# A change to a kernel

A Trainium2 kernel in Tile. Each change is traced through the code before it is run; then its result is given, and at the end why.

## The inputs

From the reference program:

~~~python
D_MODEL = 1024
BATCH = 1
SEQ = 1024
DEPTH = 1
CHUNK = 64
Q_BLOCK = 128
SB_HEADS = 8
SB_HEAD_DIM = 64
SB_WIDTH = SB_HEADS * SB_HEAD_DIM
DA_HEADS = 4
DA_HEAD_DIM = 64
DA_V_DIM = 2 * DA_HEAD_DIM
DA_QK_WIDTH = DA_HEADS * 2 * DA_HEAD_DIM
DA_V_WIDTH = DA_HEADS * DA_V_DIM
D_FF = 2816
N_SUB = 3
EPS = 1e-6
NEG = -1e30
IN_SIZES = (SB_WIDTH, SB_WIDTH, SB_WIDTH, DA_QK_WIDTH, DA_QK_WIDTH, DA_V_WIDTH, D_MODEL, D_MODEL)
IN_WIDTH = sum(IN_SIZES)
IN_SPLITS = tuple(int(v) for v in np.cumsum(IN_SIZES)[:-1])
kernel_name = "hybrid_stickbreak_diffattn_macaron_block"
_drawn_inputs = setup_inputs
def setup_inputs(seed: int = 0) -> dict:
    key = jax.random.key(seed)
    ks = jax.random.split(key, 24)
    f32 = jnp.float32
    def dense(k, shape, fan_in):
        return jax.random.normal(k, shape, f32) * fan_in ** -0.5
    L, D, F = DEPTH, D_MODEL, D_FF
    return {
        "x": jax.random.normal(ks[0], (BATCH, SEQ, D), f32),
        "c": jax.random.normal(ks[1], (BATCH, D), f32),
        "w_ada": dense(ks[2], (L, D, N_SUB * 3 * D), D),
        "b_ada": 0.01 * jax.random.normal(ks[3], (L, N_SUB * 3 * D), f32),
        "norm_pre": 1.0 + 0.05 * jax.random.normal(ks[4], (L, N_SUB, D), f32),
        "norm_post": 1.0 + 0.05 * jax.random.normal(ks[5], (L, N_SUB, D), f32),
        "ffn1_w_gate": dense(ks[6], (L, D, F), D),
        "ffn1_w_up": dense(ks[7], (L, D, F), D),
        "ffn1_w_down": dense(ks[8], (L, F, D), F),
        "w_in": dense(ks[9], (L, D, IN_WIDTH), D),
        "da_lambda_q1": 0.1 * jax.random.normal(ks[10], (L, DA_HEAD_DIM), f32),
        "da_lambda_k1": 0.1 * jax.random.normal(ks[11], (L, DA_HEAD_DIM), f32),
        "da_lambda_q2": 0.1 * jax.random.normal(ks[12], (L, DA_HEAD_DIM), f32),
        "da_lambda_k2": 0.1 * jax.random.normal(ks[13], (L, DA_HEAD_DIM), f32),
        "da_subln": 1.0 + 0.05 * jax.random.normal(ks[14], (L, DA_V_DIM), f32),
        "w_branch_sb": dense(ks[15], (L, SB_WIDTH, D), SB_WIDTH),
        "w_branch_da": dense(ks[16], (L, DA_V_WIDTH, D), DA_V_WIDTH),
        "w_out": dense(ks[17], (L, D, D), D),
        "ffn2_w_gate": dense(ks[18], (L, D, F), D),
        "ffn2_w_up": dense(ks[19], (L, D, F), D),
        "ffn2_w_down": dense(ks[20], (L, F, D), F),
    }
def setup_inputs(seed=0):
    import zlib
    import numpy as np
    out = dict(_drawn_inputs(seed))
    spreads = {}
    factors = {'b_ada': 3.752,
     'da_lambda_q1': 198.08,
     'da_subln': 3.326,
     'da_lambda_q2': 40.2,
     'da_lambda_k2': 8.0}
    for name, (base, spread) in spreads.items():
        noise = np.random.default_rng([zlib.crc32(name.encode()), seed]).standard_normal(out[name].shape)
        drawn = base * np.exp(spread * noise) if base else spread * noise
        out[name] = __import__('jax').numpy.asarray(drawn.astype(out[name].dtype))
    for name, factor in factors.items():
        out[name] = (out[name] * factor).astype(out[name].dtype)
    return out
~~~

## The kernel

This version passes the check below. Parts that the changes do not touch are left out, as marked.

~~~python
import math
from contextlib import ExitStack
import numpy as np
import concourse.bacc as bacc
import concourse.bass as bass
import concourse.tile as tile
from concourse import mybir
from concourse.bass_utils import run_bass_kernel_spmd
from concourse.masks import make_identity
F32 = mybir.dt.float32
F32R = mybir.dt.float32r
BF16 = mybir.dt.bfloat16
AF = mybir.ActivationFunctionType
ALU = mybir.AluOpType
PSUM = bass.MemoryType.PSUM
DRAM = bass.MemoryType.DRAM
P = 128
D = 1024
S = 1024
NK = D // P
NT = S // P
HALF = 512
DFF = 2816
NFF = DFF // P
EPS = 1e-6
NEG = -1e30
DA_HEADS = 4
HD = 64
LAMBDA_INIT = 0.8 - 0.6 * math.exp(-0.3 * 0)
NPAIR = NFF // 2
ROWS = 4
QT = 13
NFIRST = 3
STEPS = ((6, 8, 10), (0, 3, 6, 9), (1, 3, 5, 7), (2, 6, 9), (2, 5, 8), (4, 6, 8))
STG = 6
SB = 6
EXP_LN_TABLE = 6
SCALE = 1.0 / math.sqrt(HD)
def build(ctx, tc, A, out):
    nc = tc.nc
    V, ACT, PE, POOL, SP = nc.vector, nc.scalar, nc.tensor, nc.gpsimd, nc.sync
    const = ctx.enter_context(tc.tile_pool(name="const", bufs=1))
    dram = ctx.enter_context(tc.tile_pool(name="dram", bufs=1, space=DRAM))
    upool = ctx.enter_context(tc.tile_pool(name="upool", bufs=1))
    wpool = ctx.enter_context(tc.tile_pool(name="wpool", bufs=1))
    extra = {}
    mpool = ctx.enter_context(tc.tile_pool(name="mpool", bufs=1))
    ident = const.tile([P, P], F32, name="ident")
    make_identity(nc, ident)
    ones = const.tile([P, P], F32, name="ones")
    V.memset(ones, 1.0)
    colsT = const.tile([P, 128], F32, name="colsT")
    badaT, npreT, npostT = colsT[:, :72], colsT[:, 72:96], colsT[:, 96:120]
    few = const.tile([P, 24], F32, name="few")
    eps, lnb, warm = (few[:, n:n + 1] for n in range(3))
    V.memset(eps, EPS)
    V.memset(lnb, -32.0 * math.log(2.0))
    const.tile([P, 24], F32, name="spare")
    h_dram = [dram.tile([NT, P, D], F32, name=f"h_dram{i}") for i in range(2)]
    def bank_bufs(tag):
        return {"bufs": 6} if tag == "pa" else {}
    c_dram = dram.tile([1, D], F32, name="c_dram")
    def mod_sum(w, c, col, add, scale=1.0):
        return V.tensor_tensor_reduce(out=w, in0=w, in1=c, scale=scale, scalar=add, op0=ALU.mult, op1=ALU.add, accum_out=col)
    def mod_col(mp, j, c, add, scale=None, t=None):
        if t is None:
            t = const.tile([P, NK], F32, name=f"modcol{j}")
        for k in range(NK):
            w = mp.tile([P, D], F32, name="wada", tag="row", bufs=ROWS - 1)
            SP.dma_start(w, A["wada"][j * NK + k])
            mod_sum(w, c, t[:, k:k + 1], add[:, k:k + 1], 1.0 if scale is None else scale[:, k:k + 1])
            yield
        return t
    def pre_cols(i):
        return badaT[:, (3 * i + 1) * NK:(3 * i + 2) * NK], npreT[:, i * NK:(i + 1) * NK]
    def post_cols(i):
        return badaT[:, (3 * i + 2) * NK:(3 * i + 3) * NK], npostT[:, i * NK:(i + 1) * NK]
    def prepare_pre(i):
        add, scale = pre_cols(i)
        return V.scalar_tensor_tensor(add, add, 1.0, scale, ALU.add, ALU.mult)
    def prepare_cols():
        for i in range(3):
            if i > 0:
                prepare_pre(i)
            add, scale = post_cols(i)
            V.tensor_scalar_mul(scale, scale, 1.0 if i == 1 else 0.5)
            V.tensor_mul(add, add, scale)
    def silu_c(mp):
        c = mp.tile([P, D], F32, name="csil", tag="csil")
        SP.dma_start(c, c_dram.broadcast_to([P, D]))
        return c
    def mods(mp, i, c):
        b = yield from mod_col(mp, 3 * i, c, badaT[:, 3 * i * NK:(3 * i + 1) * NK])
        a = yield from mod_col(mp, 3 * i + 1, c, *pre_cols(i))
        ab[i] = a, b
    def mod_gate(mp, i, c):
        wide = mp.tile([P, 32], F32, name=f"gcol{i}", tag="gcol", bufs=1)
        V.memset(wide, 0.0)
        yield from mod_col(mp, 3 * i + 2, c, *post_cols(i), t=wide[:, :NK])
        turned = mp.tile([P, 32], F32, name=f"grow{i}", tag="growT", bufs=1)
        V.transpose(turned, wide)
        row = dram.tile([1, D], F32, name=f"g_dram{i}")
        for b in range(4):
            SP.dma_start(row.rearrange("o (k b c) -> b (o k) c", b=4, c=32)[b], turned[32 * b:32 * b + NK])
        gates[i] = row.broadcast_to([P, D])
    ab, gates = {}, {}
    after = []
    started = []
    made = []
    def split(src, pool=None, tag="ws", bufs=4, eng=V):
        raw = wpool.tile([P, D], F32, name="raw", tag="raw", bufs=2)
        SP.dma_start(raw, src)
        h = (pool or wpool).tile([P, D], F32R, name="wsH", tag=tag + "H", bufs=bufs)
        l = (pool or wpool).tile([P, D], F32R, name="wsL", tag=tag + "L", bufs=bufs)
        made[:] = ACT.copy(h, raw).ins, eng.tensor_sub(l, raw, h.bitcast(F32)).ins
        return h, l
    def rstd_of(src, parts=1):
        junk = mpool.tile([P, D + 64], BF16, name="junk", tag="junk", bufs=1)
        ss = mpool.tile([P, 2], F32, name="ss", tag="ss", bufs=4)
# ... lines 120 to 124 left out
        sq = mpool.tile([P, 1], F32, name="sq", tag="sq", bufs=4)
        ACT.activation(sq, ss[:, 0:1], AF.Sqrt, bias=eps)
        r = mpool.tile([P, 1], F32, name="rs", tag="rs", bufs=4)
        V.reciprocal(r, sq)
        return r
    def u_tile(c, k, half):
        pool = upool if half == 0 else extra["u1"]
        return pool.tile([P, HALF], F32R, name=f"u{c}{k}_{half}", tag=f"u{c}{k}_{half}")
    U, kept = {}, {}
    def pre_norm(src, eng=V):
        r = rstd_of(src)
        if eng is ACT:
            ACT.mul(src, src, r)
        else:
            eng.tensor_scalar_mul(src, src, r)
    def modulate(mp, ps, k, half, ab, mtag="u32", bufs=3, eng=V):
        a, b = ab
        u32 = mp.tile([P, HALF], F32, name="u32", tag=mtag, bufs=bufs)
        ACT.activation(u32, ps, AF.Identity, bias=b[:, k:k + 1], scale=a[:, k:k + 1])
        H, L = u_tile("H", k, half), u_tile("L", k, half)
        V.tensor_copy(H, u32)
        eng.tensor_sub(L, u32, H.bitcast(F32))
        U[k, half] = (H, L)
    def transposed(psum, hn, k, half, tag):
        ps = psum.tile([P, HALF], F32, name="tps", tag=tag, **bank_bufs(tag))
        for q in range(4):
            PE.transpose(ps[:, q * P:(q + 1) * P], hn[4 * half + q][:, k * P:(k + 1) * P], ident)
        return ps
    def transpose_half(mp, psum, hn, half, ab, ks=range(NK), tag="gu", **kw):
        for k in ks:
            modulate(mp, transposed(psum, hn, k, half, tag), k, half, ab, **kw)
            yield
    def mm3(ps, pairs):
        n = len(pairs)
        for i, ((aH, aL), (bH, bL)) in enumerate(pairs):
            PE.matmul(ps, aH, bH, start=i == 0, stop=False)
            PE.matmul(ps, aH, bL, start=False, stop=False)
            PE.matmul(ps, aL, bH, start=False, stop=i == n - 1)
    def wproj(ps, w, half):
        H, L = w
        mm3(ps, [((H[:, k * P:(k + 1) * P], L[:, k * P:(k + 1) * P]), U[k, half]) for k in range(NK)])
    def rstds(pool, srcs):
        n = len(srcs)
        ss = pool.tile([P, 4], F32, name="ss4", tag="ss4", bufs=2)
        for j, src in enumerate(srcs):
            junk = mpool.tile([P, D + 64], BF16, name="junk", tag="junk", bufs=1)
            ACT.activation(junk[:, :D], src, AF.Square, scale=1.0 / 32.0, accum_out=ss[:, j:j + 1])
            yield
        sq = pool.tile([P, 4], F32, name="sq4", tag="sq4", bufs=2)
        ACT.activation(sq[:, :n], ss[:, :n], AF.Sqrt, bias=eps)
        r = pool.tile([P, 4], F32, name="rs4", tag="rs4", bufs=2)
        V.reciprocal(r[:, :n], sq[:, :n])
        return r
    def post_norm_tile(y, g, res, dst, parts=1, tail=False):
        r = rstd_of(y, parts)
        cuts = [slice(0, HALF), slice(HALF, D)] if tail else [slice(0, D)]
        for c in cuts:
            V.scalar_tensor_tensor(y[:, c], y[:, c], r, g[:, c], ALU.mult, ALU.mult)
        for c in cuts:
            V.tensor_add(y[:, c], y[:, c], res[:, c])
            SP.dma_start(dst[:, c], y[:, c])
    def halves(pool, src, tag, bufs, w=HALF, eng=V):
        h = pool.tile([P, w], F32R, name=tag + "H", tag=tag + "H", bufs=bufs)
        l = pool.tile([P, w], F32R, name=tag + "L", tag=tag + "L", bufs=bufs)
        n = src.shape[1]
        h, l = h[:, :n], l[:, :n]
        ACT.copy(h, src)
        eng.tensor_sub(l, src, h.bitcast(F32))
        return h, l
    def take_first(hn, q):
        return V.tensor_sub(hn[q][:, :HALF], hn[4 + q][:, :HALF], hn[q][:, :HALF])
    def half1_blocks(pools, fp, psum, hn, abi, tag, taken=None):
        a, b = abi
        def operands(pool, names):
            for n in names:
                TB[n] = [[pool.tile([P, HALF], F32R, name=f"{n}{hl}", tag=f"{n}{hl}", bufs=4) for _ in range(4)] for hl in "HL"]
# ... lines 201 to 204 left out
        def tile(n):
            return fp.tile([P, HALF], F32, name=n, tag="q", bufs=QT)
        def put(n, j, t):
            h, l = TB[n]
            h, l = h[j], l[j]
            ACT.copy(h, t)
            V.tensor_sub(l, t, h.bitcast(F32))
        def block(n, k, half, scale, bias, tag):
            t = tile(n)
            ACT.activation(t, transposed(psum, hn, k, half, tag), AF.Identity, bias=bias, scale=scale)
            return t
        b22, t2, early = [], [], set()
        for j in range(4):
# ... lines 218 to 223 left out
            if j in kept:
                V.tensor_sub(t2[j], kept.pop(j), t2[j])
                early.add(j)
            yield
        yield
# ... lines 229 to 231 left out
        for j in range(4):
# ... lines 233 to 236 left out
            put("T4", j, t2[j])
# ... lines 238 to 243 left out
    TB = {}
    def first_half(n, j):
        return U[j, 0] if n == "B11" else U[j + 4, 0]
    def product(ps, w, bs, first, blocks=range(4)):
        H, L = w
        for k in blocks:
            ks = slice(k * P, (k + 1) * P)
            bH, bL = bs(k)
            PE.matmul(ps, H[:, ks], bH, start=first and k == 0, stop=False, skip_group_check=not first)
            PE.matmul(ps, H[:, ks], bL, start=False, stop=False, skip_group_check=not first)
            PE.matmul(ps, L[:, ks], bH, start=False, stop=k == 3, skip_group_check=not first)
    class Matrix:
        def __init__(self, fp, psum, src, gate):
            self.fp, self.psum, self.src, self.gate = fp, psum, src, gate
            self.c, self.w, self.parts = {}, None, None
        def load(self, raw=None, **kw):
            wH, wL = self.raw_halves(self.src[:, 0:2], raw, **kw)
            self.w = {"A11": (wH[:, :HALF], wL[:, :HALF]), "A12": (wH[:, HALF:], wL[:, HALF:])}
        def raw_halves(self, src, raw, **kw):
            if raw is None:
                raw = wpool.tile([P, 2, HALF], F32, name="raw", tag="raw", bufs=2)
                SP.dma_start(raw, src)
            self.r1 = raw
            return halves(wpool, raw.rearrange("p a b -> p (a b)"), "ws", 4, D, **kw)
        def sums(self, late, again, tag="s"):
            r1 = self.r1
            if again:
                pool, t = (wpool, "raw") if tag == "s" else (late, "r0")
                r1 = pool.tile([P, 2, HALF], F32, name="raw", tag=t, bufs=2)
                SP.dma_start(r1, self.src[:, 0:2])
            r2 = self.r2 = self.fp.tile([P, 2, HALF], F32, name="raw2", tag="raw2", bufs=2)
            SP.dma_start(r2, self.src[:, 2:4])
            s21 = late.tile([P, 2, HALF], F32, name="s21", tag=tag, bufs=4)
            self.s34 = s34 = late.tile([P, 2, HALF], F32, name="s34", tag=tag, bufs=4)
            V.tensor_add(s21[:, 1], r2[:, 0], r2[:, 1])
            V.tensor_sub(s21[:, 0], s21[:, 1], r1[:, 0])
            H = wpool.tile([P, D], F32R, name="wsH", tag="wsH", bufs=4)
            L = wpool.tile([P, D], F32R, name="wsL", tag="wsL", bufs=4)
# ... lines 282 to 290 left out
        def sums34(self):
            H, L = halves(wpool, self.s34.rearrange("p a b -> p (a b)"), "ws", 4, D)
            self.w["S3"], self.w["S4"] = (H[:, :HALF], L[:, :HALF]), (H[:, HALF:], L[:, HALF:])
        def last(self):
            self.w["A22"] = halves(wpool, self.r2[:, 1], "ws", 4, D)
        def q(self):
            return self.fp.tile([P, HALF], F32, name="q", tag="q", bufs=QT)
        def out(self, n, src):
            if self.gate is None:
                t = src if n != "C21" else self.q()
                ACT.activation(t, src, AF.Silu)
            else:
                t = self.gate.c[n]
                V.tensor_mul(t, src, t)
            self.c[n] = t
        def start_parts(self):
            self.bank = self.psum.tile([P, HALF], F32, name="bank", tag="pa", bufs=6)
            for k in range(4):
                product(self.bank, self.w["A11"], lambda k: first_half("B11", k), True, (k,))
                if k == 3 and not self.held:
                    self.copy11()
                yield
            tag, bufs = self.second
            b = self.psum.tile([P, HALF], F32, name="bank2", tag=tag, bufs=bufs)
            for k in range(4):
                product(b, self.w["A12"], lambda k: first_half("B21", k), True, (k,))
                if k < 3:
                    yield
            if self.c11 is None:
                self.copy11()
            V.tensor_add(self.c11, b, self.c11)
            self.out("C11", self.c11)
        def copy11(self):
            self.c11 = self.q()
            return ACT.copy(self.c11, self.bank)
        second, held, c11 = ("pb", 1), False, None
        def part(self, n=1):
            if self.parts is None:
                if self.w is None:
                    self.load()
                self.parts = self.start_parts()
            for _ in range(n):
                next(self.parts, None)
        def start(self):
            self.part(8)
        def p6(self):
            product(self.bank, self.w["S2"], block_of("T2"), False)
            self.c12 = self.q()
            ACT.copy(self.c12, self.bank)
        def p5(self):
            self.b = self.psum.tile([P, HALF], F32, name="bank2", tag="pb", bufs=1)
            product(self.b, self.w["S1"], block_of("T1"), True)
            self.c22 = self.q()
            self.copied = ACT.copy(self.c22, self.b)
        def p7(self):
            product(self.bank, self.w["S3"], block_of("T3"), False)
            self.added = V.tensor_add(self.c22, self.bank, self.c22)
            self.out("C22", self.c22)
        def p3(self):
            product(self.b, self.w["S4"], block_of("B22"), False)
            V.tensor_add(self.c12, self.b, self.c12)
            self.out("C12", self.c12)
        def p4(self):
            product(self.bank, self.w["A22"], block_of("T4"), False)
            self.out("C21", self.bank)
    def block_of(n):
        H, L = TB[n]
        return lambda k: (H[k], L[k])
    def rest(late, m, between=None):
        m.sums(late, False)
        m.sums34()
        m.last()
        if between is not None:
            between()
        m.p6()
        m.p5()
        m.p7()
        m.p3()
        m.p4()
    def rest_first(late, ms, done):
# ... lines 371 to 382 left out
        for i in range(2, len(ms)):
# ... lines 384 to 388 left out
            if nxt is not None:
                with tc.issue_after(m.copied.ins), tc.issue_after(m.added.ins):
                    nxt.sums(late, True)
            m.p3()
# ... lines 393 to 398 left out
    def hidden(late, c, hs, hd):
        a11, a12, a21, a22 = hs["C11"], hs["C21"], hs["C12"], hs["C22"]
        s21 = late.tile([P, 2, HALF], F32, name="s21", tag="s", bufs=4)
        s34 = late.tile([P, 2, HALF], F32, name="s34", tag="s", bufs=4)
# ... lines 403 to 406 left out
        for n, t in (("A11", a11), ("A12", a12), ("A22", a22)):
            hd[n, c] = dram.tile([P, HALF], F32, name=f"hd_{n}_{c}_{len(hd)}")
# ... lines 409 to 411 left out
    def store_queue(c):
        return POOL if c == NPAIR - 1 else SP
    def both(hd, n0, n1, c, t):
        d = dram.tile([P, 2, HALF], F32, name=f"d_{n0}_{c}")
        hd[n0, c], hd[n1, c] = d[:, 0], d[:, 1]
        store_queue(c).dma_start(d, t)
    def down_sums(fp, late, src, c, hd):
        r1 = wpool.tile([P, 2, HALF], F32, name="raw", tag="raw", bufs=2)
        SP.dma_start(r1, src[:, 0:2])
        r2 = fp.tile([P, 2, HALF], F32, name="raw2", tag="raw2", bufs=2)
        SP.dma_start(r2, src[:, 2:4])
        t21 = late.tile([P, 2, HALF], F32, name="t21", tag="s", bufs=4)
        t34 = late.tile([P, 2, HALF], F32, name="t34", tag="s", bufs=4)
# ... lines 425 to 430 left out
    def ffn(wg, wu, wd, start, pending, steps_fn, per_pair, steps2_fn, i, res_src, dst):
        hd = {}
        with tc.tile_pool(name="ffa", bufs=1, side="left", reuse_waits="tile") as fp, \
                tc.tile_pool(name="ffa_ps", bufs=1, space=PSUM, reuse_waits="tile") as psum:
            mats = {}
            def pair(c):
                g = Matrix(fp, psum, A[wg][c], None)
                mats[c] = g, Matrix(fp, psum, A[wu][c], g)
                return mats[c]
            first = [m for c in range(NFIRST) for m in pair(c)]
            start(fp, psum, first)
            with tc.tile_pool(name="fft", bufs=1, side="left", reuse_waits="tile") as tp, ExitStack() as more:
                pools = [tp]
                later = pending(pools, fp, psum, tag="y")
                for n, m in enumerate(first):
                    m.start()
                    if n:
                        next(later)
                with tc.tile_pool(name="ffs", bufs=1, side="left", reuse_waits="tile") as sp:
                    for m in first[:2]:
                        m.sums(sp, True, "s0")
                    for m in first[:2]:
                        m.sums34()
                pools.append(more.enter_context(tc.tile_pool(name="fft2", bufs=1, side="left", reuse_waits="tile")))
                next(later)
                for m in first[:2]:
                    m.p6()
                first[0].p5()
                for _ in later:
                    pass
                yp.close()
                with tc.tile_pool(name="late", bufs=1, side="right", reuse_waits="tile") as late:
                    steps = steps_fn(late)
                    def follow(n):
                        if n % 2 and n // 2 < NFIRST - 1:
                            hidden(late, n // 2, mats[n // 2][1].c, hd)
                        if n > 1:
                            if n % 2 == 0:
                                down_sums(fp, late, A[wd][n // 2 - 1], n // 2 - 1, hd)
                            for _ in range((per_pair(n // 2) + n % 2) // 2):
                                next(steps, None)
                    rest_first(late, first, follow)
                    for c in range(NFIRST, NPAIR):
                        for second, m in enumerate(pair(c)):
                            if second:
                                down_sums(fp, late, A[wd][c], c, hd)
                            m.start()
                            def between(m=m, c=c):
                                with tc.issue_after(m.summed.ins):
                                    hidden(late, c - 1, mats[c - 1][1].c, hd)
                                    if c == NFIRST + 1:
                                        down_sums(fp, late, A[wd][NFIRST - 1], NFIRST - 1, hd)
                            rest(late, m, None if second else between)
                        for _ in range(per_pair(c)):
                            next(steps, None)
                    hidden(late, NPAIR - 1, mats[NPAIR - 1][1].c, hd)
                    for _ in steps:
                        pass
        open_y()
        with tc.tile_pool(name="ffb0", bufs=1, side="left", reuse_waits="tile") as np_, \
                tc.tile_pool(name="ffb", bufs=1, side="left", reuse_waits="tile") as fp, \
                tc.tile_pool(name="nrm", bufs=1, side="left", reuse_waits="tile") as nrm, \
                tc.tile_pool(name="ffb_ps", bufs=4, space=PSUM, reuse_waits="tile") as psum:
            grow = np_.tile([P, D], F32, name="grow", tag="grow")
# ... lines 495 to 499 left out
            B = {"B11": 0, "B21": 2, "B22": 3}
            loads = []
            after[:] = [loads]
            def raw(n, c, cols=slice(0, HALF)):
                t = fp.tile([P, HALF], F32, name="stg", tag="stg", bufs=STG)[:, cols]
                loads.append(SP.dma_start(t, (A[wd][c][:, B[n]] if n in B else hd[n, c])[:, cols]))
                return t
            def mm(ps, s, t, ts, first, last, check, part=(0, 1, 2)):
                (sH, sL), (tH, tL) = s, t
                for n, (a, b) in enumerate(((sH, tH), (sH, tL), (sL, tH))):
                    if n in part:
                        PE.matmul(ps, a[:, ts], b, start=first and n == 0, stop=last and n == 2, skip_group_check=not check)
            copies = []
            y = [y_tile(t) for t in range(NT)]
            d0, d1 = slice(0, HALF), slice(HALF, D)
            banks = {}
            def finish(t):
                res = np_.tile([P, D], F32, name="res", tag="res", bufs=res_bufs)
                SP.dma_start(res, res_src(t))
                tail = i == 2 and t >= NT - 2
                post_norm_tile(y[t], grow, res, dst(t), 2 if tail else 1, tail)
                if i + 1 in ab:
                    pre_norm(y[t])
            def finish_all(ts):
                res, late = {}, []
                def load_res(t):
                    res[t] = np_.tile([P, D], F32, name="res", tag="res", bufs=res_bufs)
                    SP.dma_start(res[t], res_src(t))
                def moved():
                    with tc.issue_after(loads[-1].ins):
                        while late:
                            late.pop(0)()
# ... lines 532 to 553 left out
            for p, (sn, tn, bk) in enumerate((("A11", "B11", "A"), ("A12", "B21", "B"), ("S2", "T2", "A"), ("S1", "T1", "B"),
                                              ("S4", "B22", "B"), ("S3", "T3", "A"), ("A22", "T4", "A"))):
                if p in (0, 1, 3):
                    banks[bk] = [psum.tile([P, HALF], F32, name="bank" + bk, tag="p" + bk) for _ in range(4)]
# ... lines 558 to 574 left out
                        def block(c, s, t, ms=range(4), **kw):
                            for m in ms:
                                mm(bank[m], s, t, slice(m * P, (m + 1) * P), fresh and c == 0, c == NPAIR - 1, fresh, **kw)
# ... lines 578 to 651 left out
    def open_y():
        ypool[:] = [yp.enter_context(tc.tile_pool(name="ypool", bufs=1, side="right", reuse_waits="tile"))]
    def y_tile(t):
        return ypool[0].tile([P, D], F32, name=f"y{t}", tag=f"y{t}")
    open_y()
    xt = []
    def load_x(t):
        xt.append(y_tile(t))
        SP.dma_start(xt[t], A["x"][t * P:(t + 1) * P, :])
    def start0(fp, psum, mats):
        with tc.tile_pool(name="ff0", bufs=1, side="left", reuse_waits="tile") as sp:
            start0_(sp, fp, psum, mats)
    def start0_(sp, fp, psum, mats):
        ccol = sp.tile([P, NK], F32, name="ccol", tag="ccol")
# ... lines 666 to 669 left out
        SP.dma_start(colsT, A["colsT"])
        with tc.issue_after(silu.ins):
            ACT.activation(warm, eps, AF.Sqrt)
        queued = {}
        def queue(engine, f, *args, **kw):
            with tc.issue_after(queued[engine]) if engine in queued else ExitStack():
                i = f(*args, **kw)
            queued[engine] = i.ins
            return i
        def on_v(f, *args, **kw):
            return queue("V", f, *args, **kw)
        def on_a(f, *args, **kw):
            return queue("A", f, *args, **kw)
        c = sp.tile([P, D], F32, name="csil", tag="csil")
        spread = []
        for h in range(2):
            ps = psum.tile([P, HALF], F32, name="cps", tag="pa", bufs=6)
# ... lines 687 to 689 left out
        acol = const.tile([P, NK], F32, name="acol0")
        bcol = const.tile([P, NK], F32, name="bcol0")
        ab[0] = acol, bcol
        rows, raws = {}, {}
        def load_row(j):
            rows[j] = sp.tile([P, D], F32, name="w0", tag="row", bufs=10)
            SP.dma_start(rows[j], A["wada"][j])
        def load_raw(i):
            raws[i] = sp.tile([P, 2, HALF], F32, name="raw0", tag="raw0", bufs=4)
            SP.dma_start(raws[i], mats[i].src[:, 0:2])
        for k in range(5):
            if k == 4:
# ... lines 702 to 706 left out
        def shift(k):
            return on_v(mod_sum, rows[k], c, bcol[:, k:k + 1], badaT[:, k:k + 1])
        def scale(k):
            add, mul = pre_cols(0)
            return on_v(mod_sum, rows[NK + k], c, acol[:, k:k + 1], add[:, k:k + 1], mul[:, k:k + 1])
        ss = sp.tile([P, NT], F32, name="ss8", tag="ss8")
        sq = sp.tile([P, NT], F32, name="sq8", tag="sq8")
        rs = sp.tile([P, NT], F32, name="rs8", tag="rs8")
        def square(t):
            junk = mpool.tile([P, D + 64], BF16, name="junk", tag="junk", bufs=1)
            on_a(ACT.activation, junk[:, :D], xt[t], AF.Square, scale=1.0 / 32.0, accum_out=ss[:, t:t + 1])
        def root(t0, t1):
            on_a(ACT.activation, sq[:, t0:t1], ss[:, t0:t1], AF.Sqrt, bias=eps)
        def inverse(t0, t1):
            on_v(V.reciprocal, rs[:, t0:t1], sq[:, t0:t1])
        def normed(t, engine):
            if engine is ACT:
                on_a(ACT.mul, xt[t], xt[t], rs[:, t:t + 1])
            else:
                on_v(V.tensor_scalar_mul, xt[t], xt[t], rs[:, t:t + 1])
        def weights(m, raw):
            H, L = (wpool.tile([P, D], F32R, name="ws" + n, tag="ws" + n, bufs=4) for n in "HL")
            m.r1 = raw
            m.w = {n: (H[:, i * HALF:(i + 1) * HALF], L[:, i * HALF:(i + 1) * HALF]) for i, n in enumerate(("A11", "A12"))}
            flat = raw.rearrange("p a b -> p (a b)")
            on_a(ACT.copy, H, flat)
            return lambda: on_v(V.tensor_sub, L, flat, H.bitcast(F32))
        for m in mats[1:3]:
            m.second = "pa", 6
        for m in mats[:4]:
            m.held = True
        for t in range(4):
            square(t)
# ... lines 740 to 747 left out
            else:
                normed(t, ACT)
        low = weights(mats[0], raws[0])
        shift(0)
        scale(0)
        ps = transposed(psum, xt, 0, 0, "y")
        for k in range(NK):
            pool, tag, bufs = (sp, "u32", 3) if k < 4 else (fp, "q", QT)
            u32 = pool.tile([P, HALF], F32, name="u32", tag=tag, bufs=bufs)
            on_a(ACT.activation, u32, ps, AF.Identity, bias=bcol[:, k:k + 1], scale=acol[:, k:k + 1])
            if k + 1 < NK:
                ps = transposed(psum, xt, k + 1, 0, "y")
            H, L = u_tile("H", k, 0), u_tile("L", k, 0)
            on_a(ACT.copy, H, u32)
            if k in (2, 3, 4):
                square(k + 2)
            if k == 6:
                root(4, 7)
            for m in {5: mats[:2], 6: mats[2:3]}.get(k, ()):
                on_a(m.copy11)
            if k == 7:
                inverse(4, 7)
# ... lines 770 to 782 left out
            if k < 2:
                low = weights(mats[k + 1], raws[k + 1])
            U[k, 0] = H, L
            if k >= 4:
# ... lines 787 to 794 left out
            if k == 3:
                load_raw(3)
            for i, m in enumerate(mats[:3]):
                if k < 4 and i <= k:
                    m.part(k + 1 if i == k else 1)
# ... lines 800 to 802 left out
        normed(7, V)
        low = weights(mats[3], raws[3])
        for q in (1, 2, 3, 0):
            on_v(take_first, xt, q)
        low()
        mats[3].part(4)
        started.append(queued["V"])
        SP.dma_start(c_dram, c[0:1, :])
    def start_half(fp, psum, mats):
        pass
    def pending0(pools, fp, psum, tag):
        return half1_blocks(pools, fp, psum, xt, ab[0], tag, xt)
    def steps1(mp):
        with tc.issue_after(started[0]):
            prepare_cols()
        c = silu_c(mp)
        yield from mod_gate(mp, 0, c)
        yield from mods(mp, 1, c)
        yield from mod_gate(mp, 1, c)
    def steps1b(mp):
        yield from mods(mp, 2, silu_c(mp))
    def steps2(mp):
        yield from mod_gate(mp, 2, silu_c(mp))
    def no_steps(mp):
        yield
# ... lines 828 to 832 left out
def mixer(e):
# ... lines 834 to 837 left out
    tc, nc, A, wpool, dram, U = n.tc, n.nc, n.A, n.wpool, n.dram, n.U
    V, ACT, PE, POOL, SP = nc.vector, nc.scalar, nc.tensor, nc.gpsimd, nc.sync
    split, mm3, wproj, ident = n.split, n.mm3, n.wproj, n.ident
    g_d = dram.tile([2, NK, P, S], F32, name="g_d")
    y_d = dram.tile([2, 2, 2, P, 2, HALF], F32, name="y_d")
    stack0, stack = ExitStack(), ExitStack()
    n.extra["u1"] = stack0.enter_context(tc.tile_pool(name="u1", bufs=1, side="left", reuse_waits="tile"))
    with tc.tile_pool(name="mixa", bufs=1, side="left", reuse_waits="tile") as pa, \
            tc.tile_pool(name="mix_ps", bufs=2, space=PSUM, reuse_waits="tile") as psum, stack:
        lo, hi = slice(0, HD), slice(HD, P)
        class Job:
            def __init__(self, srcs):
                self.srcs = srcs
                self.order = (0, 1)
                self.w = None
                self.it = None
            def load(self):
                if self.w is None:
                    self.w = [split(s) for s in self.srcs]
            def step(self):
                if self.it is None:
                    self.load()
                    self.it = self.run()
                return next(self.it, self) is not self
            def product(self, ps, pairs):
                n = len(pairs)
                for i, ((aH, aL), (bH, bL)) in enumerate(pairs):
                    PE.matmul(ps, aH, bH, start=i == 0, stop=False)
                    yield
                    PE.matmul(ps, aH, bL, start=False, stop=False)
                    yield
                    PE.matmul(ps, aL, bH, start=False, stop=i == n - 1)
                    if i < n - 1:
                        yield
            def columns(self, half):
                ps = psum.tile([P, HALF], F32, name="pps", tag="gu")
                H, L = self.w[0]
                yield from self.product(ps, [((H[:, k * P:(k + 1) * P], L[:, k * P:(k + 1) * P]), U[k, half]) for k in range(NK)])
                return ps
            def run(self):
                for half in self.order:
                    yield from self.half(half)
                    yield
        class QJob(Job):
            def __init__(self, block, scale):
                super().__init__([A["win"][block]])
                self.scale = scale
            def half(self, half):
                if half == 0:
                    self.out = pa.tile([P, 2, S], F32R, name="q", tag="q", bufs=2)
                q = self.out
                sl = slice(half * HALF, (half + 1) * HALF)
                ps = yield from self.columns(half)
                for i, (rh, rl) in enumerate(((lo, hi), (hi, lo))):
                    ACT.mul(q[rh, i, sl], ps[rh], self.scale)
                    V.scalar_tensor_tensor(q[rl, i, sl], ps[rh], self.scale, q[rh, i, sl].bitcast(F32), ALU.mult, ALU.subtract)
        class KJob(Job):
            def __init__(self, block):
                super().__init__([A["win"][block]])
            def half(self, half):
                if half == 0:
                    self.out = (pa.tile([P, 2, S], F32R, name="kd", tag="kd", bufs=2),
                                pa.tile([P, 2, S], F32R, name="kl", tag="kl", bufs=2))
                kd, kl = self.out
                sl = slice(half * HALF, (half + 1) * HALF)
                ps = yield from self.columns(half)
                for i, (rh, rl) in enumerate(((lo, hi), (hi, lo))):
                    ACT.copy(kd[rh, i, sl], ps[rh])
                    V.tensor_sub(kl[rh, i, sl], ps[rh], kd[rh, i, sl].bitcast(F32))
                    POOL.tensor_copy(kd[rl, i, sl], kd[rh, i, sl])
                    POOL.tensor_copy(kl[rl, i, sl], kl[rh, i, sl])
        class GateJob(Job):
            def __init__(self, gi, c):
                super().__init__([A["win"][24 + gi * 8 + c]])
                self.dst = g_d[gi, c]
            def half(self, half):
                ps = yield from self.columns(half)
                gt = pa.tile([P, HALF], F32, name="gt", tag="gt", bufs=2)
                ACT.copy(gt, ps)
                SP.dma_start(self.dst[:, half * HALF:(half + 1) * HALF], gt)
        class VJob(Job):
            def __init__(self, branch, c):
                super().__init__([A["wv"][branch, c, kh] for kh in range(2)])
                self.sb = branch == 0
            def half(self, half):
                if half == 0:
                    self.out = pa.tile([P, NT, 4, 2, HD] if self.sb else [P, NT, 2, 256], F32R, name="v", tag="v")
                v = self.out
                for t in range(4 * half, 4 * half + 4):
                    ts = slice((t % 4) * P, (t % 4 + 1) * P)
                    ps = psum.tile([P, HALF], F32, name="vps", tag="z", bufs=3)[:, :256]
# ... lines 929 to 936 left out
                    H, L = (v[:, t, :, 0], v[:, t, :, 1]) if self.sb else (v[:, t, 0], v[:, t, 1])
# ... lines 938 to 947 left out
        def advance(n):
            if n > 0 and keep[0]:
                with tc.issue_after(last_pe[0].ins):
                    advance_(n)
            else:
                advance_(n)
        def advance_(n):
            for _ in range(n):
                while jobs:
                    for j in jobs[:2]:
                        j.load()
                    if jobs[0].step():
                        done[0] += 1
                        break
                    jobs.pop(0)
        def qk(q, k, i, qb, c0, c1):
            z = psum.tile([P, HALF], F32, name="z", tag="z", bufs=3)[:, :c1 - c0]
            qs = slice(qb * P, (qb + 1) * P)
            kd, kl = k
            PE.matmul(z, q[:, i, qs], kd[:, i, c0:c1], start=True, stop=False)
            last_pe[0] = PE.matmul(z, q[:, i, qs], kl[:, i, c0:c1], start=False, stop=True)
            return z
        def pieces(qb):
            L = (qb + 1) * P
            return L, [(c0, min(c0 + HALF, L)) for c0 in range(0, L, HALF)]
        hook = [None]
        def av(w0, w1, j, fill):
            def transpose(g):
                ps = psum.tile([P, 2, 256], F32, name="trp", tag="tr", bufs=2)
# ... lines 977 to 982 left out
                tH = mp.tile([P, 2, 256], F32R, name="tH", tag="tH", bufs=3)
                tL = mp.tile([P, 2, 256], F32R, name="tL", tag="tL", bufs=3)
# ... lines 985 to 988 left out
            def group(low, g, t):
                for i in range(2):
                    kb = 2 * g + i
                    half = kb == 2 * j + 1
                    qs = slice(P, 256) if half else slice(0, 256)
                    mms(low, kb, t[:, i, :P] if half else t[:, i], qs, kb == 2 * j and not low, kb == 1 and low == 1)
            def hooked():
                if hook[0] is not None:
                    hook[0]()
                    hook[0] = None
# ... lines 999 to 1014 left out
        def run_av(it, mms):
            try:
                it.send(mms)
            except StopIteration:
                pass
        def y_dst(branch, k, rows, j):
            return y_d[branch, j // 2, k // 2, rows, k % 2, (j % 2) * 256:(j % 2 + 1) * 256]
        def sb_weights(hp, par, j, q, k, fill):
            ws = []
            for qb in (2 * j, 2 * j + 1):
                L, cuts = pieces(qb)
                be = mp.tile([P, S], F32, name="be", tag="wa", bufs=4)
                f = mp.tile([P, S], F32, name="f", tag="wb", bufs=2)
# ... lines 1028 to 1043 left out
        def sb_out(hp, par, j, it, vt, fill):
            h = 2 * hp + par
            pav = psum.tile([P, HALF], F32, name="pav", tag="av", bufs=1)
            def mms(low, kb, w, qs, first, last):
                PE.matmul(pav[:, qs], vt[:, kb, h % 4].rearrange("p a d -> p (a d)"), w, start=first, stop=last)
            run_av(it, mms)
            y = mp.tile([P, 256], F32, name="ysb", tag="y32", bufs=2)
            ACT.copy(y[:HD], pav[hi, :256])
            V.tensor_add(y[:HD], pav[lo, :256], y[:HD])
            SP.dma_start(y_dst(0, hp, (lo, hi)[par], j), y[:HD])
        def da_weights(h, j, q, k, fill):
            slope = 2.0 ** (-8.0 * (h + 1) / DA_HEADS)
            ws = []
            for qb in (2 * j, 2 * j + 1):
                L, cuts = pieces(qb)
                es, rs = [], []
                for m in range(2):
                    ex = mp.tile([P, S], F32, name="ex", tag="wa" if m == 0 else "wb", bufs=4 if m == 0 else 2)
                    mx = mp.tile([P, 2], F32, name="mx", tag="mx", bufs=4)
# ... lines 1063 to 1067 left out
                    nm = mp.tile([P, 1], F32, name="nm", tag="nm", bufs=4)
# ... lines 1069 to 1071 left out
                    sm = mp.tile([P, 1], F32, name="sm", tag="sm", bufs=4)
                    ACT.activation(ex[:, :L], ex[:, :L], AF.Exp, bias=nm, scale=slope, accum_out=sm)
                    r = mp.tile([P, 1], F32, name="r", tag="r", bufs=4)
# ... lines 1075 to 1077 left out
                r2 = mp.tile([P, 1], F32, name="r2", tag="r2", bufs=4)
# ... lines 1079 to 1083 left out
        def da_out(h, j, it, vt, fill):
            pav = psum.tile([P, HALF], F32, name="pav", tag="av", bufs=1)
            o = pav[:, :256]
            def mms(low, kb, w, qs, first, last):
                cs = slice((h % 2) * P, (h % 2 + 1) * P)
                last_pe[0] = PE.matmul(o[:, qs], vt[:, kb, 0, cs], w, start=first, stop=last)
                if not low:
                    PE.matmul(o[:, qs], vt[:, kb, 1, cs], w, start=False, stop=False)
            run_av(it, mms)
            ms = mp.tile([P, 280], F32, name="ms", tag="ms", bufs=1)[:, :256]
            y = mp.tile([P, 256], F32, name="yda", tag="y32", bufs=2)
# ... lines 1095 to 1097 left out
            pn = psum.tile([P, HALF], F32, name="pn", tag="z", bufs=3)[:, :256]
            PE.matmul(pn, n.ones, ms, start=True, stop=True)
            V.tensor_scalar(ms, pn, 1.0 / P, EPS, ALU.mult, ALU.add)
            ln = mp.tile([P, 256], F32, name="ln", tag="ln", bufs=1)
# ... lines 1102 to 1109 left out
        def qk_jobs(u):
            if u < 4:
                return QJob(u, SCALE), KJob(4 + u)
            h = u - 4
            slope = 2.0 ** (-8.0 * (h + 1) / DA_HEADS)
            return QJob(12 + h, SCALE / slope), KJob(16 + h)
        cur = qk_jobs(0)
        vjob = VJob(0, 0)
        first = [cur[0], cur[1], vjob]
# ... lines 1119 to 1130 left out
        mp = stack.enter_context(tc.tile_pool(name="mixb", bufs=1, side="right", reuse_waits="tile"))
        identb = mp.tile([P, P], BF16, name="identb")
        V.tensor_copy(identb, ident)
        mask_sb = mp.tile([P, P], BF16, name="mask_sb")
        SP.dma_start(mask_sb, A["mask_sb"])
        dist = mp.tile([P, S], F32, name="dist")
        SP.dma_start(dist, A["dist"])
        subT = mp.tile([P, 16], F32, name="subT")[:, :1]
        SP.dma_start(subT, A["subT"])
        subs = mp.tile([P, 1], F32, name="subs")
        V.tensor_scalar_mul(subs, subT, 1.0 - LAMBDA_INIT)
        lam = mp.tile([P, 1], F32, name="lam")
        e2 = []
        for i in range(2):
            lq = mp.tile([P, HD], F32, name=f"lq{i}", tag="lq", bufs=2)
            SP.dma_start(lq, A[f"lq{i + 1}"].broadcast_to([P, HD]))
            lk = mp.tile([P, HD], F32, name=f"lk{i}", tag="lk", bufs=2)
            SP.dma_start(lk, A[f"lk{i + 1}"].broadcast_to([P, HD]))
            V.tensor_mul(lq, lq, lk)
            d = mp.tile([P, 1], F32, name=f"ld{i}")
            V.reduce_sum(d, lq, axis=mybir.AxisListType.X)
            ex = mp.tile([P, 1], F32, name=f"le{i}")
# ... lines 1153 to 1162 left out
        for u in range(8):
# ... lines 1164 to 1184 left out
            def fill(n):
                seen[0] += n * wt[si]
                advance(max(0, min(total, int(total * seen[0] / points)) - done[0]))
            q, k = cur[0].out, cur[1].out
            if u == 7:
                y0 = [pa.tile([P, 2, 2, HALF], F32, name="y0", tag=t, bufs=2) for t in ("q", "kd")]
# ... lines 1191 to 1234 left out
        def y_halves(src, br, kp):
            row = []
            for i in range(2):
                H, L = n.u_tile("H", br * 4 + kp * 2 + i, 1), n.u_tile("L", br * 4 + kp * 2 + i, 1)
                ACT.copy(H, src[:, i])
                V.tensor_sub(L, src[:, i], H.bitcast(F32))
                row.append((H, L))
            return row
        ys0 = [[x for kp in range(2) for x in y_halves(y0[br][:, kp], br, kp)] for br in range(2)]
    n.open_y()
    with stack0, tc.tile_pool(name="mrg", bufs=1, side="left", reuse_waits="tile") as mp, \
            tc.tile_pool(name="mrg_ps", bufs=4, space=PSUM, reuse_waits="tile") as psum:
        hn = []
        grow = mp.tile([P, D], F32, name="grow1", tag="grow")
        SP.dma_start(grow, n.gates[1])
        for half in range(2):
# ... lines 1251 to 1256 left out
            with behind:
                for br in range(2 * half):
                    row = []
                    for kp in range(2):
                        raw = mp.tile([P, 2, HALF], F32, name="yraw", tag="yraw", bufs=2)
# ... lines 1262 to 1265 left out
            for c2 in range(NK // 2):
                wb = [split(A[w][c2]) for w in ("wbs", "wbd")]
                for ci in range(2):
                    c = 2 * c2 + ci
                    parts = []
                    for br in range(2):
                        wH, wL = wb[br]
                        gt = mp.tile([P, HALF], F32, name="gt2", tag="gt2", bufs=4)
# ... lines 1274 to 1276 left out
                        ps = psum.tile([P, HALF], F32, name="bps", tag="gu")
# ... lines 1278 to 1282 left out
                    mH = mp.tile([P, HALF], F32R, name="mH", tag=f"mH{c}")
                    mL = mp.tile([P, HALF], F32R, name="mL", tag=f"mL{c}")
# ... lines 1285 to 1288 left out
            for q in range(2):
# ... lines 1290 to 1295 left out
                for t in range(4):
                    ts = slice(t * P, (t + 1) * P)
                    ps = psum.tile([P, HALF], F32, name="ops", tag="y")
# ... lines 1299 to 1302 left out
                    if q == 1:
                        tt = 4 * half + t
                        res = mp.tile([P, D], F32, name="res2", tag="res2", bufs=2)
# ... lines 1306 to 1320 left out
    def cols(w, n):
        k, m = w.shape
        return f(w.reshape(k // P, P, m // n, n).transpose(2, 1, 0, 3).reshape(m // n, P, (k // P) * n))
# ... lines 1324 to 1346 left out
def kernel(**inputs):
# ... lines 1348 to 1350 left out
    A = {}
    for name, a in arrays.items():
        A[name] = nc.dram_tensor("in_" + name, a.shape, mybir.dt.from_np(a.dtype), kind="ExternalInput").ap()
    o = nc.dram_tensor("out_0", (S, D), F32, kind="ExternalOutput").ap()
# ... lines 1355 to 1360 left out
~~~

## The check

Each version is built for the chip and then run in the instruction-level simulator with its race detector on. The run must end, and the outputs must be finite and agree with the reference within bounds. A version can fail by a data race, a semaphore race, a deadlock, NaN or inf, wrong values, a read of memory that it has not written, or a refusal by the build. The simulator fills memory that was never written with NaN and refuses most reads of bytes that still belong to an earlier tile. Tile gives a tile its slot at its first write; tiles of one tag take their slots in the order in which the code first writes them, while other ready work may be reordered; a deadlock over slots is found when the kernel is built.

## Change 1, to the kernel above

~~~diff
--- before.py
+++ after.py
@@ -234,6 +234,8 @@
                 H21, L21 = (t.bitcast(F32) for t in U[j + 4, 0])
                 V.tensor_sub(t2[j], H21, t2[j])
                 V.tensor_add(t2[j], t2[j], L21)
+            if j == 1:
+                yield
             put("T4", j, t2[j])
         yield
         for j in range(4):
@@ -318,12 +320,16 @@
                     yield
             if self.c11 is None:
                 self.copy11()
+            if self.later == "add":
+                yield
             V.tensor_add(self.c11, b, self.c11)
+            if self.later == "out":
+                yield
             self.out("C11", self.c11)
         def copy11(self):
             self.c11 = self.q()
             return ACT.copy(self.c11, self.bank)
-        second, held, c11 = ("pb", 1), False, None
+        second, held, c11, later = ("pb", 1), False, None, None
         def part(self, n=1):
             if self.parts is None:
                 if self.w is None:
@@ -443,7 +449,8 @@
                 pools = [tp]
                 later = pending(pools, fp, psum, tag="y")
                 for n, m in enumerate(first):
-                    m.start()
+                    with tc.issue_after(started[0]) if m.later else ExitStack():
+                        m.start()
                     if n:
                         next(later)
                 with tc.tile_pool(name="ffs", bufs=1, side="left", reuse_waits="tile") as sp:
@@ -456,6 +463,8 @@
                 for m in first[:2]:
                     m.p6()
                 first[0].p5()
+                with tc.issue_after(first[0].copied.ins):
+                    next(later)
                 for _ in later:
                     pass
                 yp.close()
@@ -735,6 +744,8 @@
             m.second = "pa", 6
         for m in mats[:4]:
             m.held = True
+        for m, later in zip(mats, ("add", "out", "add")):
+            m.later = later
         for t in range(4):
             square(t)
             root(t, t + 1)
@@ -805,6 +816,7 @@
         for q in (1, 2, 3, 0):
             on_v(take_first, xt, q)
         low()
+        on_a(ACT.activation, warm, eps, AF.Silu)
         mats[3].part(4)
         started.append(queued["V"])
         SP.dma_start(c_dram, c[0:1, :])
~~~

### Trace

1. The hunks in order.
- half1_blocks: a `yield` at j == 1, before `put("T4", 1, ...)`. It touches `t2` (tag "q", `QT = 13`) and the T4 operand tiles.
- start_parts: an optional yield before the C11 add or before `out`. It touches PSUM `b` ("pb" or "pa") and `c11` ("q").
- Class default: `later` becomes None.
- ffn loop: `m.start()` runs under `issue_after(started[0])` where `m.later` is set.
- ffn after p5: one extra `next(later)` under `issue_after(first[0].copied.ins)`.
- start0_: mats 0, 1, 2 get "add", "out", "add".
- start0_ end: an extra Silu activation into `warm`.

2. Does the extra yield in start_parts lose work? A matrix without `later` has four yields, then three, and its eighth `next` finishes. With `later` there are eight yields and the ninth call finishes. For mats 0 the printed calls `m.part(k + 1 if i == k else 1)` give 1 at each of k = 0 to 3, so 4. Mats 1 takes 2 at k = 1 and then 1 twice, so 4. Mats 2 takes 3 and then 1, so 4. The later calls (800-802) are left out. Whatever remains, `self.part(8)` in `start()` runs it: even from 4 calls, 4 + 8 = 12 exceeds 9, and `next(self.parts, None)` tolerates the end. Every C11 is completed in the ffn loop at the latest.

3. Is `mats[0].c["C11"]` there when mats 1 reads it? `t = self.gate.c[n]` for mats 1 runs after its "out" yield. If each got eight calls in start0_, the remaining work is done at n = 0 (add and Silu) and then n = 1 (multiply). Tile tracks the data dependence ACT to V on that tile. The order holds.

4. PSUM slots held longer. Tag "pa" has 6 slots. The first writes are two `cps` tiles (read off early), then bank0, bank1, bank2, the second banks b1 and b2 (`m.second = "pa", 6`), and bank3 from `mats[3].part(4)`. After the `cps` tiles that is 3 + 2 + 1 = 6, which fits without any release. Mats 1 is "out", so b1 is read by its add early. Mats 2 is "add", so b2 is held until n = 2. bank4 is written at n = 4 and bank5 at n = 5, after the adds that read b1 and b2. Mats 0's `b` holds the single "pb" slot until n = 0; the next printed "pb" writer is mats 3 at n = 3. No new tile precedes the release that it needs.

5. Could `issue_after(started[0])` close a cycle? `started[0]` is the last queued V instruction, printed as `low()` after four `take_first`. They need normed xt and mats 3's ACT copy. Its wsH/wsL are the fourth of 4 buffers, so they need no release from an add. `started.append` runs inside `start(fp, psum, first)`, before the loop. In the second feed-forward `m.later` is None and the index is not evaluated. Nothing in front of `started[0]` needs the deferred adds: step 4 gives bank3 its slot, and the "q" tiles of that phase are few (three c11 and four u32 against 13).

6. The warm activation: `on_a(ACT.activation, warm, eps, AF.Silu)` reads `eps`, which `V.memset(eps, EPS)` wrote, and writes `warm`, a [P, 1] column already used the same way with Sqrt. Operands are SBUF fp32, and Silu is already used in `out`. The Trainium skill's ScalarE page says that a function absent from the active set gives garbage, but that a load is placed before each activation that needs one; an extra Silu costs at most switches. `warm` is read by no printed line.

7. Does the generator still line up? The first loop yields four times and the bare `yield` is the fifth. The ffn loop calls `next(later)` at n = 1 to 5, five times. The call after fft2 is appended is the sixth and now stops at j == 1 with T4[0] put. Then p6, p6 and p5 are written, and the new `next` is the seventh, stopping at the yield after the T4 loop. That yield exists, so no StopIteration arises; the `for` drains the rest. pending for the second feed-forward is left out; its half1_blocks gains the same yield.

8. Do p6 and p5 read operands not yet made? They read T2 and T1. Between the old and the new stopping point lie only `put("T4", j, t2[j])` for j = 1 to 3 and the in-place t2 updates, so only T4 is later. T4 is read in p4, printed in `rest`; rest_first is partly left out but is called after `for _ in later`. T4 is therefore written first.

9. The tight count is the "q" slots at p5, since t2[1..3] now live across p6 and p5. Do the 13 slots suffice? Live are C11 of three gates: mats 0, 2 and 4 (an up matrix multiplies into its gate's tile and its own c11 is freed), 3. `b22` takes 4, as its list appears used later. `t2` has 4 entries, of which t2[0] is freed by T4[0], leaving 3. Then c12 of mats 0, c12 of mats 1 and c22 of mats 0 make 3. The total is 3 + 4 + 3 + 3 = 13, exactly QT. The tile `copied` writes is the thirteenth.

10. If it were fourteen, `copied` would wait for t2[1], freed by the ACT copy of T4[1], which `issue_after(first[0].copied.ins)` puts behind `copied`: a cycle. So is there an unseen fourteenth tile? Lines 218-223 and 240-243 are left out. Before the change, n = 5 held three C11, c11 of mats 5, four t2 and four b22, 12; a further set of four held to the end could not have fitted. A lone temporary in the first loop is freed by work traced before the sixth `next`. One permanent extra is possible only in unseen lines and is not assumed. T4[0]'s copy is outside the new `issue_after`, so t2[0] frees without waiting for `copied`.

11. Does the deferral race? T4 copies, adds and p5 go through Tile's tracked tiles; `issue_after` only adds edges, so no semaphore wait disappears. The subtraction in `put` runs on V and waits on the ACT copy by data; it cannot get ahead. The T4 operands' tiles have 4 buffers per half, so none is recycled. Arithmetic is unchanged, so values are the same.

12. Weighing: the riskiest new access is the write of `c22` in p5 with three t2 tiles still live. The count of 13 against `QT = 13` closes it, given that `put("T4", 0, ...)` precedes the new yield. The remaining risk is an unseen "q" tile, which would show as a deadlock at build. The forecast is that the version should pass.

Verdict before the run: it passes the check (chance of passing: 77 in 100).

### Result

The version passed the check.

## Why change 1 passed

A near version deadlocked:

~~~text
DeadlockException: Deadlock detected!
Tile raw_1063 (needed by I-1064, InstDMACopy from kernel.py::426) is waiting for a slot of tag 'raw' (without tag= or offset=, a tile's tag is its name) of pool 'wpool' (bufs=2); all of that tag's slots are held by raw_859, raw_997.
Tile q_754 (needed by I-755, InstTensorCopy from kernel.py::350) is waiting for a slot of tag 'q' (without tag= or offset=, a tile's tag is its name) of pool 'ffa' (bufs=13); all of that tag's slots are held by b22_474, b22_497, b22_535, b22_592, q_347, q_374, q_568, q_725, q_739, t2_481, t2_504, t2_542, t2_599.
[cut]
~~~

From that version to this one:

~~~diff
--- before.py
+++ after.py
@@ -235,5 +235,5 @@
                 V.tensor_sub(t2[j], H21, t2[j])
                 V.tensor_add(t2[j], t2[j], L21)
-            if j == 0:
+            if j == 1:
                 yield
             put("T4", j, t2[j])
~~~

Slots of tag "q", `QT = 13`, are the tight point. `first[0].p5()` writes c22 while `next(later)` under `tc.issue_after(first[0].copied.ins)` keeps the ACT copies of the remaining T4 blocks behind that write. A t2 tile is released only after `put("T4", j, t2[j])` reads it, so a t2 slot needed by p5 must come free earlier.

With the yield at `if j == 1`, `put("T4", 0, t2[0])` is traced before p6, p6 and p5 and outside that `issue_after`. Held then: three C11, four b22, three t2, two c12 and c22, which makes 13.

The near version yielded at `if j == 0`. Its message shows the slots taken by four b22, four t2 and five q tiles, while q_754, an InstTensorCopy, waits. The five are likely three C11 and two c12, and q_754 likely p5's c22: the fourteenth. Each t2 waits for a T4 copy that is queued behind `copied`, and `copied` waits for a slot. The raw_1063 wait is likely a consequence.

The rule is Tile's slot count from the code and message, plus the order set by `issue_after`. The build stopped, so that version gave no program for a chip.

The trace in hindsight. The forecast was right. Step 9 decided it: 3 + 4 + 3 + 3 = 13, with step 10 naming the cycle that a fourteenth tile would close. The near version's message confirms the count: four b22, four t2 and five q fill the tag, and q_754 is one too many.



Steps 7, 9 and 10 rested on left-out parts of half1_blocks; step 9 guessed that b22 stays live. The message shows all four b22 held, and the pass settles step 10's doubt about an unseen permanent "q" tile. Step 2 left the calls in start0_ open, and the pass shows only that they do not break this run.

To carry over. When a generator's yield moves releases behind an instruction through `issue_after`, count that instruction's tag with every tile still held, and check that enough tiles are released by work traced before the yield.
